# A change to a kernel

A Trainium2 kernel in Tile. Each change is traced through the code before it is run; then its result is given, and at the end why.

## The inputs

From the reference program:

~~~python
D_MODEL = 1024
BATCH = 1
SEQ = 512
DEPTH = 2
A_HEADS = 4
A_HEAD_DIM = 256
A_WIDTH = A_HEADS * A_HEAD_DIM
A_CHUNK = 64
CONV_WIDTH = 4
B_GROUPS = 4
B_GROUP_DIM = 256
B_WIDTH = B_GROUPS * B_GROUP_DIM
POOL_WINDOWS = (2, 4, 8, 16)
C_HEADS = 16
C_HEAD_DIM = 64
C_WIDTH = C_HEADS * C_HEAD_DIM
KV_RANK = 256
IDX_HEADS = 4
IDX_DIM = 64
TOP_K_MAX = 256
Q_BLOCK = 128
NUM_BUCKETS = 32
MAX_DISTANCE = 128
EPS = 1e-6
N_EVEN = (DEPTH + 1) // 2
N_ODD = DEPTH // 2
EVEN_SPLITS = (A_WIDTH, A_WIDTH, A_WIDTH, A_WIDTH, A_WIDTH, 2 * A_HEADS, B_WIDTH, B_WIDTH)
EVEN_IN = sum(EVEN_SPLITS)
ODD_SPLITS = (C_WIDTH, KV_RANK, IDX_HEADS * IDX_DIM, IDX_DIM, IDX_HEADS, C_WIDTH)
ODD_IN = sum(ODD_SPLITS)
kernel_name = 'hybrid_mlstm_pool_dsa_gated'
_drawn_inputs = setup_inputs
def setup_inputs(seed: int = 0) -> dict:
    key = jax.random.key(seed)
    ks = jax.random.split(key, 20)
    nrm = jax.random.normal
    f32 = jnp.float32
    b_i = 0.1 * nrm(ks[4], (N_EVEN, A_HEADS), f32)
    b_f = jnp.linspace(3.0, 6.0, A_HEADS, dtype=f32)[None] + 0.1 * nrm(ks[5], (N_EVEN, A_HEADS), f32)
    return {
        'x': nrm(ks[0], (BATCH, SEQ, D_MODEL), f32),
        'e_norm': 1.0 + 0.02 * nrm(ks[1], (N_EVEN, D_MODEL), f32),
        'e_w_in': nrm(ks[2], (N_EVEN, D_MODEL, EVEN_IN), f32) * D_MODEL ** -0.5,
        'e_conv': nrm(ks[3], (N_EVEN, CONV_WIDTH, 2 * A_WIDTH), f32) * CONV_WIDTH ** -0.5,
        'e_b_if': jnp.concatenate([b_i, b_f], axis=-1),
        'e_g_head': 1.0 + 0.02 * nrm(ks[6], (N_EVEN, A_HEADS, A_HEAD_DIM), f32),
        'e_w_pool': nrm(ks[7], (N_EVEN, B_GROUPS, B_GROUP_DIM, B_GROUP_DIM), f32) * B_GROUP_DIM ** -0.5,
        'e_s_pool': 1.0 + 0.02 * nrm(ks[8], (N_EVEN, B_WIDTH), f32),
        'e_w_out': nrm(ks[9], (N_EVEN, A_WIDTH + B_WIDTH, D_MODEL), f32) * (A_WIDTH + B_WIDTH) ** -0.5,
        'o_norm': 1.0 + 0.02 * nrm(ks[10], (N_ODD, D_MODEL), f32),
        'o_w_in': nrm(ks[11], (N_ODD, D_MODEL, ODD_IN), f32) * D_MODEL ** -0.5,
        'o_g_kv': 1.0 + 0.02 * nrm(ks[12], (N_ODD, KV_RANK), f32),
        'o_w_uk': nrm(ks[13], (N_ODD, KV_RANK, C_WIDTH), f32) * KV_RANK ** -0.5,
        'o_w_uv': nrm(ks[14], (N_ODD, KV_RANK, C_WIDTH), f32) * KV_RANK ** -0.5,
        'o_g_q': 1.0 + 0.02 * nrm(ks[15], (N_ODD, C_HEAD_DIM), f32),
        'o_g_k': 1.0 + 0.02 * nrm(ks[16], (N_ODD, C_HEAD_DIM), f32),
        'o_w_out': nrm(ks[17], (N_ODD, C_WIDTH, D_MODEL), f32) * C_WIDTH ** -0.5,
        'rel_bias': 0.5 * nrm(ks[18], (NUM_BUCKETS, C_HEADS), f32),
    }
def setup_inputs(seed=0):
    import zlib
    import numpy as np
    out = dict(_drawn_inputs(seed))
    spreads = {}
    factors = {'e_norm': 2.727,
     'e_g_head': 5.667,
     'e_s_pool': 6.663,
     'o_norm': 5.295,
     'o_g_kv': 8.0,
     'o_g_q': 8.0,
     'o_g_k': 8.0}
    for name, (base, spread) in spreads.items():
        noise = np.random.default_rng([zlib.crc32(name.encode()), seed]).standard_normal(out[name].shape)
        drawn = base * np.exp(spread * noise) if base else spread * noise
        out[name] = __import__('jax').numpy.asarray(drawn.astype(out[name].dtype))
    for name, factor in factors.items():
        out[name] = (out[name] * factor).astype(out[name].dtype)
    return out
~~~

## The kernel

This version passes the check below.

~~~python
import math
from contextlib import ExitStack
import concourse.bass as bass
import concourse.tile as tile
from concourse import mybir
from concourse._compat import with_exitstack
F32 = mybir.dt.float32
F32R = mybir.dt.float32r
AF = mybir.ActivationFunctionType
ALU = mybir.AluOpType
AX = mybir.AxisListType
S = 512
D = 1024
NT = 4
NK = 8
EPS = 1e-6
BIG = 1e30
MARK = -3e38
O_IDENT, O_TRI, O_SMASK, O_TMASK, O_RC, O_SEL = 0, 128, 256, 384, 896, 912
N_CONST = 912 + 512
def shape_constants():
    import numpy as np
    c = np.zeros((128, N_CONST), np.float32)
    i = np.arange(128)
    c[:, O_IDENT:O_IDENT + 128] = np.eye(128)
    c[:, O_TRI:O_TRI + 128] = i[:, None] <= i[None, :]
    c[:, O_SMASK:O_SMASK + 128] = np.where(i[:, None] <= i[None, :], 0.0, -BIG)
    c[:, O_TMASK + 384:O_TMASK + 512] = np.where(i[:, None] >= i[None, :], 0.0, -BIG)
    c[:, O_RC:O_RC + 16] = 1.0 / np.arange(1, 17)
    for h in range(4):
        c[h, O_SEL + h * 128:O_SEL + (h + 1) * 128] = -1.0
    dist = np.maximum(255 - np.arange(384), 0)
    large = 16 + (np.log(np.maximum(dist, 1) / 16.0) / math.log(8.0) * 16).astype(np.int32)
    bucket = np.where(dist < 16, dist, np.minimum(large, 31))
    onehot = np.zeros((32, 384), np.float32)
    onehot[bucket, np.arange(384)] = 1.0
    return c, onehot
@with_exitstack
def trunk(ctx: ExitStack, tc: tile.TileContext, a: dict, out: bass.AP):
    nc = tc.nc
    V, A, G, T = nc.vector, nc.scalar, nc.gpsimd, nc.tensor
    per = ctx.enter_context(tc.tile_pool(name="per", bufs=1))
    wp = ctx.enter_context(tc.tile_pool(name="wp", bufs=3))
    sm = ctx.enter_context(tc.tile_pool(name="sm", bufs=2))
    PSUM = bass.MemoryType.PSUM
    ps = {}
    ps_pools = ExitStack()
    def psum_pools(**banks):
        ps_pools.close()
        ps.clear()
        for n, b in banks.items():
            ps[n] = ps_pools.enter_context(tc.tile_pool(name="ps_" + n, bufs=b, space=PSUM))
    ctx.callback(ps_pools.close)
    psum_pools(mm=4, bg=4)
    def bank(n):
        return ps[n].tile([128, 512], F32, name=n)
    def mm():
        return bank("mm")
    dr = ctx.enter_context(tc.tile_pool(name="dr", bufs=1, space=bass.MemoryType.DRAM))
    def bg():
        return bank("bg")
    cst = per.tile([128, N_CONST], F32, name="cst")
    nc.sync.dma_start(cst, a["consts"])
    ident = cst[:, O_IDENT:O_IDENT + 128]
    tri = cst[:, O_TRI:O_TRI + 128]
    smask = cst[:, O_SMASK:O_SMASK + 128]
    tmask = cst[:, O_TMASK:O_TMASK + 512]
    rc = cst[:, O_RC:O_RC + 16]
    def bcast_rows(name, n):
        t = per.tile([128, n], F32, name="b_" + name)
        src = a[name]
        G.dma_start(t, bass.AP(tensor=src.tensor, offset=src.offset, ap=[[0, 128], [1, n]]))
        return t
    def load_small(name, shape):
        t = per.tile(shape, F32, name="s_" + name)
        G.dma_start(t, a[name])
        return t
    norm_pool = ExitStack()
    nm = norm_pool.enter_context(tc.tile_pool(name="nm", bufs=1))
    g_bc = nm.tile([128, D], F32, name="g_bc")
    def load_g(name):
        src = a[name]
        nc.sync.dma_start(g_bc, bass.AP(tensor=src.tensor, offset=src.offset, ap=[[0, 128], [1, D]]))
    ones = per.tile([128, 128], F32, name="ones")
    V.memset(ones, 1.0)
    mhalf = per.tile([128, 16], F32, name="mhalf")
    V.memset(mhalf, -0.5)
    def sub_f32r(dst, src, h):
        V.tensor_tensor(dst, src, h.bitcast(F32), op=ALU.subtract)
    def split(h, l, src):
        A.copy(h, src)
        sub_f32r(l, src, h)
    def inv_rms(dst, ss, n):
        V.tensor_scalar(ss, ss, EPS, None, op0=ALU.add)
        G.tensor_tensor(dst, ss, mhalf[:, :n], op=ALU.pow)
    def wtile(shape, loads):
        n = math.prod(shape)
        raw = wp.tile([128, 1024], F32, name="raw")
        wh = wp.tile([128, 1024], F32R, name="wh")
        wl = wp.tile([128, 1024], F32R, name="wl")
        def view(t):
            t = t[:, :n]
            if len(shape) == 2:
                t = t.rearrange("p (x y) -> p x y", x=shape[0])
            return t
        for sl, src in loads:
            nc.sync.dma_start(view(raw)[:, sl[0], sl[1]], src)
        split(wh[:, :n], wl[:, :n], raw[:, :n])
        return view(wh), view(wl)
    ALL = slice(None)
    def wrows(w, r0, nk, c0, n):
        return w[r0:r0 + 128 * nk, c0:c0 + n].rearrange("(k p) c -> p k c", p=128)
    def dense_tok(act, ks, cols, evac, groups=(range(NT),), alloc=None):
        n = sum(x[2] for x in cols)
        step = min(1024 // n, len(ks))
        ws = {}
        for tts in groups:
            acc = {t: alloc(t) if alloc else mm() for t in tts}
            for k0 in range(0, len(ks), step):
                kk = ks[k0:k0 + step]
                if k0 not in ws:
                    loads, off = [], 0
                    for w, c0, m in cols:
                        loads.append(((ALL, slice(off, off + m)), wrows(w, 128 * kk[0], len(kk), c0, m)))
                        off += m
                    ws[k0] = wtile([len(kk), n], loads)
                wh, wl = ws[k0]
                for t in tts:
                    for j, k in enumerate(kk):
                        ah, al = act(k)
                        ts = slice(128 * t, 128 * t + 128)
                        first, last = (k0 + j == 0), (k0 + j == len(ks) - 1)
                        T.matmul(acc[t][:, :n], ah[:, ts], wh[:, j], start=first, stop=False)
                        T.matmul(acc[t][:, :n], ah[:, ts], wl[:, j], start=False, stop=False)
                        T.matmul(acc[t][:, :n], al[:, ts], wh[:, j], start=False, stop=last)
                    if k0 + step >= len(ks):
                        evac(t, acc[t])
    def dense_ch(act, cols, evac):
        loads, off = [], 0
        for w, c0, m in cols:
            loads.append(((ALL, slice(off, off + m)), wrows(w, 0, NK, c0, m)))
            off += m
        wh, wl = wtile([NK, 128], loads)
        ps = mm()
        for k in range(NK):
            ah, al = act(k)
            T.matmul(ps, wh[:, k], ah, start=(k == 0), stop=False)
            T.matmul(ps, wh[:, k], al, start=False, stop=False)
            T.matmul(ps, wl[:, k], ah, start=False, stop=(k == NK - 1))
        evac(ps)
    y_h = per.tile([128, 8, S], F32R, name="y_h")
    y_l = per.tile([128, 8, S], F32R, name="y_l")
    xn_h = per.tile([128, NK, S], F32R, name="xn_h")
    xn_l = per.tile([128, NK, S], F32R, name="xn_l")
    xn = lambda k: (xn_h[:, k], xn_l[:, k])
    def norm_tile(x, t):
        xs = nm.tile([128, D], F32, name="n_xs")
        ss = sm.tile([128, 1], F32, name="n_ss")
        r = sm.tile([128, 1], F32, name="n_r")
        A.activation(xs, x, AF.Square, scale=1.0 / 32, accum_out=ss)
        inv_rms(r, ss, 1)
        V.scalar_tensor_tensor(xs, x, r, g_bc, op0=ALU.mult, op1=ALU.mult)
        ts = slice(128 * t, 128 * t + 128)
        for k0 in (0, 4):
            pt = bg().rearrange("p (a b) -> p a b", a=4)
            for k in range(4):
                T.transpose(pt[:, k], xs[:, 128 * (k0 + k):128 * (k0 + k + 1)], ident)
            split(xn_h[:, k0:k0 + 4, ts], xn_l[:, k0:k0 + 4, ts], pt)
    xv = a["x"].rearrange("b (t p) c -> p (b t) c", p=128)
    load_g("e_norm")
    with tc.tile_pool(name="xt", bufs=4) as xp:
        for t in range(NT):
            xt = xp.tile([128, D], F32, name="xt")
            nc.sync.dma_start(xt, xv[:, t])
            norm_tile(xt, t)
    x_mid = dr.tile([NT, 128, D], F32, name="x_mid")
    x_one = dr.tile([NT, 128, D], F32, name="x_one")
    lines = dr.tile([16, 128, 384], F32, name="lines")
    def bias_lines():
        with tc.tile_pool(name="pr", bufs=1) as pr_:
            rb = pr_.tile([32, 16], F32, name="rb")
            rb31 = pr_.tile([32, 16], F32, name="rb31")
            oneh = pr_.tile([32, 384], F32, name="oneh")
            G.dma_start(rb, a["rel_bias"])
            G.dma_start(oneh, a["onehot"])
            src = a["rel_bias"]
            G.dma_start(rb31, bass.AP(tensor=src.tensor, offset=src.offset + 31 * 16, ap=[[0, 32], [1, 16]]))
            V.tensor_tensor(rb, rb, rb31, op=ALU.subtract)
            p = bg()
            T.matmul(p[0:16, 0:384], rb, oneh, start=True, stop=True)
            lsb = pr_.tile([16, 384], F32, name="lsb")
            A.copy(lsb, p[0:16, 0:384])
            G.dma_start(lines, lsb[:, None, :].to_broadcast([16, 128, 384]))
    w_in, w_out = a["e_w_in"], a["e_w_out"]
    with ExitStack() as l0:
        pv = l0.enter_context(tc.tile_pool(name="pv", bufs=1))
        bif = bcast_rows("e_b_if", 8)
        conv = load_small("conv", [128, 16, 4])
        spool = load_small("spool", [128, 8])
        v_h = pv.tile([128, NT, 2, 258], F32R, name="v_h")
        v_l = pv.tile([128, NT, 2, 258], F32R, name="v_l")
        zb4 = pv.tile([128, NT, 2, 2], F32, name="zb4")
        V.memset(zb4, 0.0)
        V.memset(zb4[:, :, :, 0], 1.0)
        A.copy(v_h[:, :, :, 256:258], zb4)
        V.memset(zb4[:, :, :, 0], 0.0)
        V.tensor_copy(v_l[:, :, :, 256:258], zb4)
        gt = pv.tile([128, NT, 8], F32, name="gt")
        a_tok = pv.tile([128, NT, 4], F32, name="a_tok")
        e_negm = pv.tile([128, NT, 4], F32, name="e_negm")
        m_row = pv.tile([4, S], F32, name="m_row")
        def tok_v(h, with_gates=False):
            e = h % 2
            def ev(t, ps):
                split(v_h[:, t, e, 0:256], v_l[:, t, e, 0:256], ps[:, 0:256])
                if with_gates:
                    V.tensor_tensor(gt[:, t], ps[:, 256:264], bif, op=ALU.add)
            dense_tok(xn, range(NK), [(w_in, 2048 + 256 * h, 256)] + ([(w_in, 5120, 8)] if with_gates else []), ev)
        def gate_chain():
            with tc.tile_pool(name="pg", bufs=1) as pg:
                f = gt[:, :, 4:8]
                nf = pg.tile([128, NT, 4], F32, name="nf")
                lf = pg.tile([128, NT, 4], F32, name="lf")
                V.scalar_tensor_tensor(nf, f, -1.0, f, op0=ALU.mult, op1=ALU.min)
                A.activation(nf, nf, AF.Exp)
                A.activation(nf, nf, AF.Ln, bias=ones[:, 0:1])
                V.scalar_tensor_tensor(lf, f, 0.0, nf, op0=ALU.min, op1=ALU.subtract)
                pb = bg()
                for t in range(NT):
                    o = pb[:, 4 * t:4 * t + 4]
                    for j in range(t + 1):
                        T.matmul(o, tri if j == t else ones, lf[:, j], start=(j == 0), stop=(j == t))
                b = pg.tile([128, NT, 4], F32, name="b_cum")
                V.tensor_copy(b, pb[:, 0:16].rearrange("p (t h) -> p t h", t=NT))
                V.tensor_tensor(a_tok, gt[:, :, 0:4], b, op=ALU.subtract)
                pa = bg()
                for t in range(NT):
                    T.transpose(pa[0:4, 128 * t:128 * t + 128], a_tok[:, t], ident)
                a_row = pg.tile([4, S], F32, name="a_row")
                V.tensor_copy(a_row, pa[0:4, :])
                V.tensor_tensor_scan(m_row, a_row, a_row, 0.0, ALU.max, ALU.max)
                pm = bg()
                for t in range(NT):
                    T.transpose(pm[:, 4 * t:4 * t + 4], m_row[:, 128 * t:128 * t + 128], ident[0:4, 0:4])
                V.tensor_tensor(b, b, pm[:, 0:16].rearrange("p (t h) -> p t h", t=NT), op=ALU.add)
                A.activation(e_negm, b, AF.Exp, scale=-1.0)
        tok_v(0, True)
        tok_v(1)
        gate_chain()
        bias_lines()
        with tc.tile_pool(name="p0b", bufs=2) as pb_:
            ub = [pb_.tile([128, 16 + S], F32, name=f"ub{i}", bufs=1) for i in range(2)]
            for i in range(2):
                V.memset(ub[i][:, 0:16], 0.0)
            for g in range(4):
                win = 2 << g
                pl_h = pb_.tile([128, 2, S], F32R, name="pl_h")
                pl_l = pb_.tile([128, 2, S], F32R, name="pl_l")
                for c in range(2):
                    u = ub[c]
                    def ev_u(ps):
                        A.copy(u[:, 16:], ps)
                        s, d = u, 1
                        while d < win:
                            s2 = pb_.tile([128, 16 + S], F32, name="ws", bufs=3)
                            G.tensor_tensor(s2[:, 2 * d - 1:], s[:, 2 * d - 1:], s[:, d - 1:16 + S - d], op=ALU.add)
                            s, d = s2, 2 * d
                        pl = pb_.tile([128, S], F32, name="pl")
                        V.scalar_tensor_tensor(pl, s[:, 16:], 1.0 / win, u[:, 16:], op0=ALU.mult, op1=ALU.subtract)
                        n = win - 1
                        tmp = pb_.tile([128, 16], F32, name="pfix")
                        G.tensor_tensor(tmp[:, :n], s[:, 16:16 + n], rc[:, :n], op=ALU.mult)
                        G.tensor_tensor(pl[:, :n], tmp[:, :n], u[:, 16:16 + n], op=ALU.subtract)
                        split(pl_h[:, c], pl_l[:, c], pl)
                    dense_ch(xn, [(w_in, 5128 + 256 * g + 128 * c, 128)], ev_u)
                sz = pb_.tile([128, 2, S], F32, name="sz")
                for c in range(2):
                    dense_ch(xn, [(w_in, 6152 + 256 * g + 128 * c, 128)],
                             lambda ps: A.activation(sz[:, c], ps, AF.Silu))
                wh, wl = wtile([2, 256], [((ALL, ALL), a["e_w_pool"][g].rearrange("(k p) c -> p k c", p=128))])
                for c in range(2):
                    p = bg()
                    cs = slice(128 * c, 128 * c + 128)
                    for k in range(2):
                        T.matmul(p, wh[:, k, cs], pl_h[:, k], start=(k == 0), stop=False)
                        T.matmul(p, wh[:, k, cs], pl_l[:, k], start=False, stop=False)
                        T.matmul(p, wl[:, k, cs], pl_h[:, k], start=False, stop=(k == 1))
                    yb = pb_.tile([128, S], F32, name="yb")
                    V.scalar_tensor_tensor(yb, p, spool[:, 2 * g + c:2 * g + c + 1], sz[:, c],
                                           op0=ALU.mult, op1=ALU.mult)
                    split(y_h[:, 2 * g + c], y_l[:, 2 * g + c], yb)
        with ExitStack() as la:
            p0 = la.enter_context(tc.tile_pool(name="p0a", bufs=1))
            t0 = la.enter_context(tc.tile_pool(name="t0a", bufs=2))
            gz, so, qT, kT, W = {}, {}, {}, {}, {}
            def tok_o(pr):
                so[pr] = p0.tile([128, NT, 512], F32, name="so")
                dense_tok(xn, range(NK), [(w_in, 3072 + 512 * pr, 512)],
                          lambda t, ps: A.activation(so[pr][:, t], ps, AF.Sigmoid))
            def tok_z(pr):
                gz[pr] = p0.tile([128, NT, 512], F32, name="gz")
                gh = p0.tile([128, 512], F32, name="gh")
                src = a["e_g_head"]
                G.dma_start(gh, bass.AP(tensor=src.tensor, offset=src.offset + 512 * pr, ap=[[0, 128], [1, 512]]))
                def ev(t, ps):
                    A.activation(gz[pr][:, t], ps, AF.Silu)
                    G.tensor_tensor(gz[pr][:, t], gz[pr][:, t], gh, op=ALU.mult)
                dense_tok(xn, range(NK), [(w_in, 4096 + 512 * pr, 512)], ev)
            def conv_proj(is_k, h):
                th = p0.tile([128, 2, S], F32R, name="k_h" if is_k else "q_h")
                tl = p0.tile([128, 2, S], F32R, name="k_l" if is_k else "q_l")
                for c in range(2):
                    ch = 1024 * is_k + 256 * h + 128 * c
                    def ev(ps):
                        w = conv[:, ch // 128]
                        u = t0.tile([128, S], F32, name="cv", tag="cv")
                        A.activation(u, ps, AF.Copy, scale=w[:, 3:4])
                        for j in (1, 2, 3):
                            V.scalar_tensor_tensor(u[:, j:], ps[:, :S - j], w[:, 3 - j:4 - j], u[:, j:],
                                                   op0=ALU.mult, op1=ALU.add)
                        A.activation(u, u, AF.Silu)
                        split(th[:, c], tl[:, c], u)
                    dense_ch(xn, [(w_in, ch, 128)], ev)
                return th, tl
            def weights(h):
                (qh, ql), (kh, kl) = qT[h], kT[h]
                pn = bg()
                T.matmul(pn, cst[0:4, O_SEL + 128 * h:O_SEL + 128 * h + 128], m_row, start=True, stop=True)
                md = t0.tile([128, NT, 128], F32, name="md", bufs=1)
                V.tensor_tensor(md, pn.rearrange("p (t s) -> p t s", t=NT),
                                smask[:, None, :].to_broadcast([128, NT, 128]), op=ALU.add)
                es = []
                for j in range(NT):
                    n = S - 128 * j
                    e = t0.tile([128, n], F32, name=f"e{j}", bufs=1)
                    es.append(e)
                    bias = a_tok[:, j, h:h + 1]
                    A.activation(e[:, 0:128], md[:, j], AF.Exp, bias=bias)
                    if n > 128:
                        A.activation(e[:, 128:], pn[:, 128 * j + 128:], AF.Exp, bias=bias)
                W[h] = []
                for j in range(NT):
                    n = S - 128 * j
                    m = max(n, 256)
                    lo = S - m
                    p = bg()
                    ks = slice(128 * j, 128 * j + 128)
                    for c in range(2):
                        T.matmul(p[:, lo:], kh[:, c, ks], qh[:, c, lo:], start=(c == 0), stop=False)
                        T.matmul(p[:, lo:], kh[:, c, ks], ql[:, c, lo:], start=False, stop=False)
                        T.matmul(p[:, lo:], kl[:, c, ks], qh[:, c, lo:], start=False, stop=(c == 1))
                    w = es[j]
                    V.scalar_tensor_tensor(w, p[:, S - n:], 1.0 / 16, w, op0=ALU.mult, op1=ALU.mult)
                    wh = t0.tile([128, n], F32R, name=f"w{j}h")
                    wl = t0.tile([128, n], F32R, name=f"w{j}l")
                    split(wh, wl, w)
                    W[h].append((wh, wl))
            def readout(h):
                pr, e = divmod(h, 2)
                cs = slice(256 * e, 256 * e + 256)
                ss = t0.tile([128, NT], F32, name="h_ss")
                for t in range(NT):
                    p = bg()
                    for j in range(t + 1):
                        ts = slice(128 * (t - j), 128 * (t - j) + 128)
                        wh, wl = W[h][j]
                        T.matmul(p[:, 0:258], wh[:, ts], v_h[:, j, e], start=(j == 0), stop=False)
                        T.matmul(p[:, 0:258], wh[:, ts], v_l[:, j, e], start=False, stop=False)
                        T.matmul(p[:, 0:258], wl[:, ts], v_h[:, j, e], start=False, stop=(j == t))
                    den = t0.tile([128, 1], F32, name="den")
                    V.tensor_scalar(den, p[:, 256:257], -1.0, e_negm[:, t, h:h + 1], op0=ALU.mult, op1=ALU.max)
                    V.tensor_scalar(den, p[:, 256:257], den, None, op0=ALU.max)
                    V.reciprocal(den, den)
                    o = so[pr][:, t, cs]
                    V.scalar_tensor_tensor(o, p[:, 0:256], den, o, op0=ALU.mult, op1=ALU.mult)
                    sq = t0.tile([128, 256], F32, name="h_sq", tag="cv")
                    A.activation(sq, o, AF.Square, scale=1.0 / 16, accum_out=ss[:, t:t + 1])
                r = t0.tile([128, NT], F32, name="h_r")
                inv_rms(r, ss, NT)
                for t in range(NT):
                    o = so[pr][:, t, cs]
                    V.scalar_tensor_tensor(o, o, r[:, t:t + 1], gz[pr][:, t, cs], op0=ALU.mult, op1=ALU.mult)
            def e_out_b():
                for hf in range(2):
                    def ev(t, ps):
                        cs = slice(512 * hf, 512 * hf + 512)
                        xr = t0.tile([128, 512], F32, name="xr", tag="cv")
                        nc.sync.dma_start(xr, xv[:, t, cs])
                        V.tensor_tensor(xr, ps, xr, op=ALU.add)
                        nc.sync.dma_start(x_mid[t, :, cs], xr)
                    dense_tok(lambda k: (y_h[:, k - 8], y_l[:, k - 8]), range(8, 16), [(w_out, 512 * hf, 512)], ev)
            ya = {}
            def ya_transpose(pr):
                for c in range(4):
                    p = bg()
                    for t in range(NT):
                        T.transpose(p[:, 128 * t:128 * t + 128], so[pr][:, t, 128 * c:128 * c + 128], ident)
                    split(ya[0][:, 4 * pr + c], ya[1][:, 4 * pr + c], p)
            tok_o(0)
            e_out_b()
            ya[0] = y_h
            ya[1] = y_l
            tok_z(0)
            for h in (0, 1):
                qT[h] = conv_proj(0, h)
                kT[h] = conv_proj(1, h)
                weights(h)
                readout(h)
            ya_transpose(0)
            for h in (2, 3):
                qT[h] = conv_proj(0, h)
                kT[h] = conv_proj(1, h)
                weights(h)
            tok_v(2)
            tok_v(3)
            tok_o(1)
            tok_z(1)
            readout(2)
            readout(3)
            ya_transpose(1)
    load_g("o_norm")
    with tc.tile_pool(name="px", bufs=1) as px:
        x_res = px.tile([128, NT, D], F32, name="x_res")
        for t in range(NT):
            nc.sync.dma_start(x_res[:, t], x_mid[t])
        for hf in range(2):
            def ev(t, ps):
                xs = x_res[:, t, 512 * hf:512 * hf + 512]
                V.tensor_tensor(xs, ps, xs, op=ALU.add)
                if hf == 1:
                    nc.sync.dma_start(x_one[t], x_res[:, t])
                    norm_tile(x_res[:, t], t)
            dense_tok(lambda k: (y_h[:, k], y_l[:, k]), range(8), [(w_out, 512 * hf, 512)], ev)
    norm_pool.close()
    w_in, w_out = a["o_w_in"], a["o_w_out"]
    w_uk, w_uv = a["o_w_uk"], a["o_w_uv"]
    psum_pools(mm=2, bg=1, qk=2, tr=2, po=1)
    both = lambda t: bank(("mm", "qk", "mm", "qk")[t])
    p1 = ctx.enter_context(tc.tile_pool(name="p1", bufs=1))
    t1 = ctx.enter_context(tc.tile_pool(name="t1", bufs=2))
    gkv = bcast_rows("o_g_kv", 256)
    gq8 = load_small("gq", [128, 1])
    gk = load_small("gk", [128, 1])
    V.tensor_scalar(gq8, gq8, 0.125, None, op0=ALU.mult)
    ckv_h = p1.tile([128, 2, S], F32R, name="ckv_h")
    ckv_l = p1.tile([128, 2, S], F32R, name="ckv_l")
    wi = p1.tile([128, NT, 4], F32, name="wi")
    def ev_ckv(t, ps):
        A.activation(wi[:, t], ps[:, 256:260], AF.Copy, scale=1.0 / 16)
        sq = t1.tile([128, 256], F32, name="c_sq", tag="q_sq")
        ss = t1.tile([128, 1], F32, name="c_ss")
        r = t1.tile([128, 1], F32, name="c_r")
        A.activation(sq, ps[:, 0:256], AF.Square, scale=1.0 / 16, accum_out=ss)
        inv_rms(r, ss, 1)
        V.scalar_tensor_tensor(sq, ps[:, 0:256], r, gkv, op0=ALU.mult, op1=ALU.mult)
        p = bg()[:, 0:256].rearrange("p (c t) -> p c t", c=2)
        for c in range(2):
            T.transpose(p[:, c], sq[:, 128 * c:128 * c + 128], ident)
        ts = slice(128 * t, 128 * t + 128)
        split(ckv_h[:, :, ts], ckv_l[:, :, ts], p)
    dense_tok(xn, range(NK), [(w_in, 1024, 256), (w_in, 1600, 4)], ev_ckv, alloc=both)
    qi_h = p1.tile([128, 2, S], F32R, name="qi_h", tag="aq_h", bufs=2)
    qi_l = p1.tile([128, 2, S], F32R, name="qi_l", tag="aq_l", bufs=2)
    ki_h = p1.tile([128, S], F32R, name="ki_h", tag="ak_h", bufs=2)
    ki_l = p1.tile([128, S], F32R, name="ki_l", tag="ak_l", bufs=2)
    dense_ch(xn, [(w_in, 1536, 64), (w_in, 1536, 64)], lambda ps: split(ki_h, ki_l, ps))
    for j in range(2):
        dense_ch(xn, [(w_in, 1280 + 128 * j, 128)], lambda ps: split(qi_h[:, j], qi_l[:, j], ps))
    smk = {0: tmask[:, 384:512]}
    sel = {}
    def scores(i):
        n = 128 * (i + 1)
        qs = slice(128 * i, 128 * i + 128)
        acc = sel[i] = p1.tile([128, n], F32, name=f"sel{i}")
        for h in range(4):
            p = bank("qk")
            e, c = 64 * (h % 2), h // 2
            es = slice(e, e + 64)
            T.matmul(p[:, :n], qi_h[es, c, qs], ki_h[es, :n], start=True, stop=False)
            T.matmul(p[:, :n], qi_h[es, c, qs], ki_l[es, :n], start=False, stop=False)
            T.matmul(p[:, :n], qi_l[es, c, qs], ki_h[es, :n], start=False, stop=True)
            rl = t1.tile([128, 512], F32, name="relu", tag="cb")
            A.activation(rl[:, :n], p[:, :n], AF.Relu)
            V.scalar_tensor_tensor(acc, rl[:, :n], wi[:, i, h:h + 1], tmask[:, 512 - n:] if h == 0 else acc,
                                   op0=ALU.mult, op1=ALU.add)
    def select(i):
        acc = sel[i]
        m8 = t1.tile([128, 8], F32, name="m8")
        for _ in range(16):
            V.max(m8, acc)
            V.match_replace(acc, m8, acc, MARK)
        V.tensor_scalar(acc, acc, MARK, -BIG, op0=ALU.not_equal, op1=ALU.mult)
        smk[i] = acc
    Q = {}
    GR = ((0, 1), (2, 3))
    def head_norm(dst_h, dst_l, gain):
        qn = {}
        def ev(t, ps):
            src = ps[:, 0:256].rearrange("p (h c) -> p h c", h=4)
            sq = t1.tile([128, 4, 64], F32, name="q_sq", tag="q_sq")
            ss = t1.tile([128, 4], F32, name="q_ss")
            r = t1.tile([128, 4], F32, name="q_r")
            A.activation(sq, src, AF.Square, scale=0.125)
            V.tensor_reduce(ss, sq, axis=AX.X, op=ALU.add)
            inv_rms(r, ss, 4)
            qn[t] = q = t1.tile([128, 4, 64], F32, name="q_n", bufs=4)
            V.tensor_tensor(q, src, r[:, :, None].to_broadcast([128, 4, 64]), op=ALU.mult)
            if t % 2 == 0:
                return
            p = bg().rearrange("p (c t) -> p c t", c=2)
            for c in range(2):
                for u in (t - 1, t):
                    T.transpose(p[:, c, 128 * (u - t + 1):128 * (u - t + 2)], qn[u][:, 2 * c:2 * c + 2], ident)
            ts = slice(128 * t - 128, 128 * t + 128)
            A.activation(dst_h[:, :, ts], p, AF.Copy, scale=gain)
            V.scalar_tensor_tensor(dst_l[:, :, ts], p, gain, dst_h[:, :, ts].bitcast(F32),
                                   op0=ALU.mult, op1=ALU.subtract)
        return ev
    def project(c):
        q_h = p1.tile([128, 2, S], F32R, name="aq_h", tag="aq_h", bufs=2)
        q_l = p1.tile([128, 2, S], F32R, name="aq_l", tag="aq_l", bufs=2)
        k_h = p1.tile([128, 2, S], F32R, name="ak_h", tag="ak_h", bufs=2)
        k_l = p1.tile([128, 2, S], F32R, name="ak_l", tag="ak_l", bufs=2)
        v_h = p1.tile([128, NT, 256], F32R, name="av_h", tag="av_h", bufs=2)
        v_l = p1.tile([128, NT, 256], F32R, name="av_l", tag="av_l", bufs=2)
        z = p1.tile([128, 2, S], F32, name="az", tag="az", bufs=2)
        ck = lambda k: (ckv_h[:, k], ckv_l[:, k])
        dense_tok(xn, range(NK), [(w_in, 256 * c, 256)], head_norm(q_h, q_l, gq8), GR)
        dense_tok(ck, range(2), [(w_uk, 256 * c, 256)], head_norm(k_h, k_l, gk), GR)
        dense_tok(ck, range(2), [(w_uv, 256 * c, 256)],
                  lambda t, ps: split(v_h[:, t], v_l[:, t], ps[:, 0:256]), GR)
        for j in range(2):
            dense_ch(xn, [(w_in, 1604 + 256 * c + 128 * j, 128)],
                     lambda ps: A.activation(z[:, j], ps, AF.Silu))
        bias = p1.tile([128, 4, 256], F32, name="abias", tag="abias", bufs=1)
        for e in range(4):
            ap = lines[4 * c + e]
            G.dma_start(bias[:, e], bass.AP(tensor=ap.tensor, offset=ap.offset + 127, ap=[[383, 128], [1, 256]]))
        Q[c] = (q_h, q_l, k_h, k_l, v_h, v_l, z, bias)
    def attend(c, i):
        q_h, q_l, k_h, k_l, v_h, v_l, z, bias = Q[c]
        n = 128 * (i + 1)
        nn = max(n, 256)
        qs = slice(128 * i, 128 * i + 128)
        lo = max(n - 256, 0)
        for pr in range(2):
            probs = []
            for e in range(2):
                hd = 2 * pr + e
                es = slice(64 * e, 64 * e + 64)
                p = bank("qk")
                T.matmul(p[:, :nn], q_h[es, pr, qs], k_h[es, pr, :nn], start=True, stop=False)
                T.matmul(p[:, :nn], q_h[es, pr, qs], k_l[es, pr, :nn], start=False, stop=False)
                T.matmul(p[:, :nn], q_l[es, pr, qs], k_h[es, pr, :nn], start=False, stop=True)
                cb = t1.tile([128, 512], F32, name="cb", tag="cb")
                if lo:
                    G.tensor_copy(cb[:, :lo], smk[i][:, :lo])
                G.tensor_tensor(cb[:, lo:n], smk[i][:, lo:n], bias[:, hd, 256 - (n - lo):], op=ALU.add)
                lg = t1.tile([128, 512], F32, name="lg", tag="lg", bufs=4)
                st = t1.tile([128, 4], F32, name="st", bufs=4)
                V.tensor_tensor_reduce(out=lg[:, :n], in0=p[:, :n], in1=cb[:, :n], scale=-1.0, scalar=3e38,
                                       op0=ALU.add, op1=ALU.min, accum_out=st[:, 0:1])
                A.activation(lg[:, :n], lg[:, :n], AF.Exp, scale=-1.0, bias=st[:, 0:1], accum_out=st[:, 1:2])
                V.reciprocal(st[:, 2:3], st[:, 1:2])
                V.tensor_scalar(lg[:, :n], lg[:, :n], st[:, 2:3], None, op0=ALU.mult)
                probs.append(lg)
            po = bank("po")
            for s0 in range(0, i + 1, 2):
                ss = range(s0, min(s0 + 2, i + 1))
                p = bank("tr")
                for s in ss:
                    for e in range(2):
                        T.transpose(p[:, 256 * (s - s0) + 128 * e:256 * (s - s0) + 128 * e + 128],
                                    probs[e][:, 128 * s:128 * s + 128], ident)
                m = 256 * len(ss)
                pt_h = t1.tile([128, 512], F32R, name="pt_h", bufs=2)
                pt_l = t1.tile([128, 512], F32R, name="pt_l", bufs=2)
                split(pt_h[:, :m], pt_l[:, :m], p[:, :m])
                for s in ss:
                    cs = slice(128 * pr, 128 * pr + 128)
                    ps = slice(256 * (s - s0), 256 * (s - s0) + 256)
                    T.matmul(po[:, :256], v_h[:, s, cs], pt_h[:, ps], start=(s == 0), stop=False)
                    T.matmul(po[:, :256], v_l[:, s, cs], pt_h[:, ps], start=False, stop=False)
                    T.matmul(po[:, :256], v_h[:, s, cs], pt_l[:, ps], start=False, stop=(s == i))
            y = t1.tile([128, 128], F32, name="y")
            for e in range(2):
                es = slice(64 * e, 64 * e + 64)
                V.tensor_tensor(y[es], po[es, 128 * e:128 * e + 128], z[es, pr, qs], op=ALU.mult)
            split(y_h[:, 2 * c + pr, qs], y_l[:, 2 * c + pr, qs], y)
    for i in (1, 2, 3):
        scores(i)
    project(0)
    for i in range(NT):
        if i < 3:
            select(i + 1)
        attend(0, i)
    for c in range(1, 4):
        project(c)
        for i in range(NT):
            attend(c, i)
    ov = out.rearrange("b (t p) c -> p (b t) c", p=128)
    for hf in range(2):
        def ev(t, ps):
            cs = slice(512 * hf, 512 * hf + 512)
            o = t1.tile([128, 512], F32, name="o_sb", tag="lg", bufs=4)
            nc.sync.dma_start(o, x_one[t, :, cs])
            V.tensor_tensor(o, ps, o, op=ALU.add)
            nc.sync.dma_start(ov[:, t, cs], o)
        dense_tok(lambda k: (y_h[:, k], y_l[:, k]), range(8), [(w_out, 512 * hf, 512)], ev, alloc=both)
def layout(inputs):
    import numpy as np
    f = lambda n: np.ascontiguousarray(np.asarray(inputs[n]))
    r = {n: f(n) for n in ("x", "rel_bias")}
    for n in ("e_norm", "e_w_in", "e_b_if", "e_g_head", "e_w_pool", "e_w_out",
              "o_norm", "o_w_in", "o_g_kv", "o_w_uk", "o_w_uv", "o_w_out"):
        r[n] = np.ascontiguousarray(f(n)[0])
    r["conv"] = np.ascontiguousarray(f("e_conv")[0].reshape(4, 16, 128).transpose(2, 1, 0))
    r["spool"] = np.ascontiguousarray(f("e_s_pool")[0].reshape(8, 128).T)
    for n, m in (("gq", "o_g_q"), ("gk", "o_g_k")):
        g = f(m)[0]
        r[n] = np.ascontiguousarray(np.concatenate([g, g])[:, None])
    r["consts"], r["onehot"] = shape_constants()
    return r
def kernel(**inputs):
    import concourse.bacc as _bacc
    from concourse.bass_utils import run_bass_kernel_spmd as _run
    nc = _bacc.Bacc("TRN2", target_bir_lowering=False, num_devices=1)
    host = layout(inputs)
    arrays, aps = {}, {}
    for name, arr in host.items():
        arrays[f"in_{name}_dram"] = arr
        aps[name] = nc.dram_tensor(f"in_{name}_dram", arr.shape, mybir.dt.from_np(arr.dtype),
                                   kind="ExternalInput").ap()
    out = nc.dram_tensor("out_0_dram", (1, S, D), F32, kind="ExternalOutput").ap()
    with tile.TileContext(nc) as tc:
        trunk(tc, aps, out)
    r = _run(nc, [arrays], core_ids=[0])
    return r.results[0]["out_0_dram"]
~~~

## The check

Each version is built for the chip and then run in the instruction-level simulator with its race detector on. The run must end, and the outputs must be finite and agree with the reference within bounds. A version can fail by a data race, a semaphore race, a deadlock, NaN or inf, wrong values, a read of memory that it has not written, or a refusal by the build. The simulator fills memory that was never written with NaN and refuses most reads of bytes that still belong to an earlier tile. Tile gives a tile its slot at its first write; tiles of one tag take their slots in the order in which the code first writes them, while other ready work may be reordered; a deadlock over slots is found when the kernel is built. The race detector takes semaphore waits and drains, with what follows from them, as order. Queue order serves between TensorE's matmuls and transposes, except in the row-tile case below; on another engine it does not order a compute instruction's write after an earlier compute instruction's read, whatever the distance. It also counts as data races, when nothing orders them, two engines on one PSUM bank and 32-partition quadrant, reads included; two matmuls from different row tiles of one tiling mode into one bank and quadrant; and two Pool instructions in which different Q7 cores both read or both write the same 16 partitions, the cores being counted from each operand's start partition. A wait on an engine's compute instruction covers its earlier compute instructions. Most reads of SBUF or PSUM bytes last written under another tensor's name are refused, padding included.

## Change 1, to the kernel above

~~~diff
--- before.py
+++ after.py
@@ -16,8 +16,8 @@
 EPS = 1e-6
 BIG = 1e30
 MARK = -3e38
-O_IDENT, O_TRI, O_SMASK, O_TMASK, O_RC, O_SEL = 0, 128, 256, 384, 896, 912
-N_CONST = 912 + 512
+O_IDENT, O_TMASK, O_RC, O_TRI, O_SMASK, O_SEL = 0, 128, 640, 656, 784, 912
+N_CONST, N_KEEP = 912 + 512, 656
 def shape_constants():
     import numpy as np
     c = np.zeros((128, N_CONST), np.float32)
@@ -59,21 +59,18 @@
     dr = ctx.enter_context(tc.tile_pool(name="dr", bufs=1, space=bass.MemoryType.DRAM))
     def bg():
         return bank("bg")
-    cst = per.tile([128, N_CONST], F32, name="cst")
-    nc.sync.dma_start(cst, a["consts"])
+    cst = per.tile([128, N_KEEP], F32, name="cst")
     ident = cst[:, O_IDENT:O_IDENT + 128]
-    tri = cst[:, O_TRI:O_TRI + 128]
-    smask = cst[:, O_SMASK:O_SMASK + 128]
     tmask = cst[:, O_TMASK:O_TMASK + 512]
     rc = cst[:, O_RC:O_RC + 16]
     def bcast_rows(name, n):
         t = per.tile([128, n], F32, name="b_" + name)
         src = a[name]
-        G.dma_start(t, bass.AP(tensor=src.tensor, offset=src.offset, ap=[[0, 128], [1, n]]))
+        nc.sync.dma_start(t, bass.AP(tensor=src.tensor, offset=src.offset, ap=[[0, 128], [1, n]]))
         return t
     def load_small(name, shape):
         t = per.tile(shape, F32, name="s_" + name)
-        G.dma_start(t, a[name])
+        nc.sync.dma_start(t, a[name])
         return t
     norm_pool = ExitStack()
     nm = norm_pool.enter_context(tc.tile_pool(name="nm", bufs=1))
@@ -90,12 +87,12 @@
     def split(h, l, src):
         A.copy(h, src)
         sub_f32r(l, src, h)
-    def inv_rms(dst, ss, n):
-        V.tensor_scalar(ss, ss, EPS, None, op0=ALU.add)
+    def inv_rms(dst, ss, n, eps=EPS):
+        V.tensor_scalar(ss, ss, eps, None, op0=ALU.add)
         G.tensor_tensor(dst, ss, mhalf[:, :n], op=ALU.pow)
     def wtile(shape, loads):
         n = math.prod(shape)
-        raw = wp.tile([128, 1024], F32, name="raw")
+        raw = wp.tile([128, 1024], F32, name="raw", bufs=2)
         wh = wp.tile([128, 1024], F32R, name="wh")
         wl = wp.tile([128, 1024], F32R, name="wl")
         def view(t):
@@ -167,11 +164,13 @@
                 T.transpose(pt[:, k], xs[:, 128 * (k0 + k):128 * (k0 + k + 1)], ident)
             split(xn_h[:, k0:k0 + 4, ts], xn_l[:, k0:k0 + 4, ts], pt)
     xv = a["x"].rearrange("b (t p) c -> p (b t) c", p=128)
-    load_g("e_norm")
     with tc.tile_pool(name="xt", bufs=4) as xp:
         for t in range(NT):
             xt = xp.tile([128, D], F32, name="xt")
             nc.sync.dma_start(xt, xv[:, t])
+            if t == 0:
+                load_g("e_norm")
+                nc.sync.dma_start(cst, a["consts"][:, 0:N_KEEP])
             norm_tile(xt, t)
     x_mid = dr.tile([NT, 128, D], F32, name="x_mid")
     x_one = dr.tile([NT, 128, D], F32, name="x_one")
@@ -181,19 +180,24 @@
             rb = pr_.tile([32, 16], F32, name="rb")
             rb31 = pr_.tile([32, 16], F32, name="rb31")
             oneh = pr_.tile([32, 384], F32, name="oneh")
-            G.dma_start(rb, a["rel_bias"])
-            G.dma_start(oneh, a["onehot"])
+            nc.sync.dma_start(rb, a["rel_bias"])
+            nc.sync.dma_start(oneh, a["onehot"])
             src = a["rel_bias"]
-            G.dma_start(rb31, bass.AP(tensor=src.tensor, offset=src.offset + 31 * 16, ap=[[0, 32], [1, 16]]))
+            nc.sync.dma_start(rb31, bass.AP(tensor=src.tensor, offset=src.offset + 31 * 16, ap=[[0, 32], [1, 16]]))
             V.tensor_tensor(rb, rb, rb31, op=ALU.subtract)
             p = bg()
             T.matmul(p[0:16, 0:384], rb, oneh, start=True, stop=True)
             lsb = pr_.tile([16, 384], F32, name="lsb")
             A.copy(lsb, p[0:16, 0:384])
-            G.dma_start(lines, lsb[:, None, :].to_broadcast([16, 128, 384]))
+            for h in range(16):
+                nc.sync.dma_start(lines[h], lsb[h:h + 1, None, :].to_broadcast([1, 128, 384]))
     w_in, w_out = a["e_w_in"], a["e_w_out"]
     with ExitStack() as l0:
         pv = l0.enter_context(tc.tile_pool(name="pv", bufs=1))
+        cst0 = pv.tile([128, N_CONST - N_KEEP], F32, name="cst0")
+        nc.sync.dma_start(cst0, a["consts"][:, N_KEEP:])
+        tri = cst0[:, O_TRI - N_KEEP:O_TRI - N_KEEP + 128]
+        smask = cst0[:, O_SMASK - N_KEEP:O_SMASK - N_KEEP + 128]
         bif = bcast_rows("e_b_if", 8)
         conv = load_small("conv", [128, 16, 4])
         spool = load_small("spool", [128, 8])
@@ -226,12 +230,15 @@
                 A.activation(nf, nf, AF.Ln, bias=ones[:, 0:1])
                 V.scalar_tensor_tensor(lf, f, 0.0, nf, op0=ALU.min, op1=ALU.subtract)
                 pb = bg()
-                for t in range(NT):
-                    o = pb[:, 4 * t:4 * t + 4]
-                    for j in range(t + 1):
-                        T.matmul(o, tri if j == t else ones, lf[:, j], start=(j == 0), stop=(j == t))
-                b = pg.tile([128, NT, 4], F32, name="b_cum")
-                V.tensor_copy(b, pb[:, 0:16].rearrange("p (t h) -> p t h", t=NT))
+                T.matmul(pb[:, 0:16], tri, lf.rearrange("p t h -> p (t h)"), start=True, stop=True)
+                T.matmul(pb[:, 16:32], ones, lf.rearrange("p t h -> p (t h)"), start=True, stop=True)
+                b = pg.tile([128, 2, NT, 4], F32, name="b_cum")
+                V.tensor_copy(b, pb[:, 0:32].rearrange("p (a t h) -> p a t h", a=2, t=NT))
+                tot, b = b[:, 1], b[:, 0]
+                for t in range(1, NT):
+                    if t > 1:
+                        V.tensor_tensor(tot[:, t - 1], tot[:, t - 1], tot[:, t - 2], op=ALU.add)
+                    V.tensor_tensor(b[:, t], b[:, t], tot[:, t - 1], op=ALU.add)
                 V.tensor_tensor(a_tok, gt[:, :, 0:4], b, op=ALU.subtract)
                 pa = bg()
                 for t in range(NT):
@@ -301,7 +308,7 @@
                 gz[pr] = p0.tile([128, NT, 512], F32, name="gz")
                 gh = p0.tile([128, 512], F32, name="gh")
                 src = a["e_g_head"]
-                G.dma_start(gh, bass.AP(tensor=src.tensor, offset=src.offset + 512 * pr, ap=[[0, 128], [1, 512]]))
+                nc.sync.dma_start(gh, bass.AP(tensor=src.tensor, offset=src.offset + 512 * pr, ap=[[0, 128], [1, 512]]))
                 def ev(t, ps):
                     A.activation(gz[pr][:, t], ps, AF.Silu)
                     G.tensor_tensor(gz[pr][:, t], gz[pr][:, t], gh, op=ALU.mult)
@@ -325,7 +332,7 @@
             def weights(h):
                 (qh, ql), (kh, kl) = qT[h], kT[h]
                 pn = bg()
-                T.matmul(pn, cst[0:4, O_SEL + 128 * h:O_SEL + 128 * h + 128], m_row, start=True, stop=True)
+                T.matmul(pn, cst0[0:4, O_SEL - N_KEEP + 128 * h:O_SEL - N_KEEP + 128 * h + 128], m_row, start=True, stop=True)
                 md = t0.tile([128, NT, 128], F32, name="md", bufs=1)
                 V.tensor_tensor(md, pn.rearrange("p (t s) -> p t s", t=NT),
                                 smask[:, None, :].to_broadcast([128, NT, 128]), op=ALU.add)
@@ -439,9 +446,8 @@
     p1 = ctx.enter_context(tc.tile_pool(name="p1", bufs=1))
     t1 = ctx.enter_context(tc.tile_pool(name="t1", bufs=2))
     gkv = bcast_rows("o_g_kv", 256)
-    gq8 = load_small("gq", [128, 1])
+    gq = load_small("gq", [128, 1])
     gk = load_small("gk", [128, 1])
-    V.tensor_scalar(gq8, gq8, 0.125, None, op0=ALU.mult)
     ckv_h = p1.tile([128, 2, S], F32R, name="ckv_h")
     ckv_l = p1.tile([128, 2, S], F32R, name="ckv_l")
     wi = p1.tile([128, NT, 4], F32, name="wi")
@@ -493,16 +499,16 @@
         smk[i] = acc
     Q = {}
     GR = ((0, 1), (2, 3))
-    def head_norm(dst_h, dst_l, gain):
+    def head_norm(dst_h, dst_l, gain, unit):
         qn = {}
         def ev(t, ps):
             src = ps[:, 0:256].rearrange("p (h c) -> p h c", h=4)
             sq = t1.tile([128, 4, 64], F32, name="q_sq", tag="q_sq")
             ss = t1.tile([128, 4], F32, name="q_ss")
             r = t1.tile([128, 4], F32, name="q_r")
-            A.activation(sq, src, AF.Square, scale=0.125)
+            A.activation(sq, src, AF.Square, scale=unit)
             V.tensor_reduce(ss, sq, axis=AX.X, op=ALU.add)
-            inv_rms(r, ss, 4)
+            inv_rms(r, ss, 4, EPS * 64 * unit * unit)
             qn[t] = q = t1.tile([128, 4, 64], F32, name="q_n", bufs=4)
             V.tensor_tensor(q, src, r[:, :, None].to_broadcast([128, 4, 64]), op=ALU.mult)
             if t % 2 == 0:
@@ -525,17 +531,17 @@
         v_l = p1.tile([128, NT, 256], F32R, name="av_l", tag="av_l", bufs=2)
         z = p1.tile([128, 2, S], F32, name="az", tag="az", bufs=2)
         ck = lambda k: (ckv_h[:, k], ckv_l[:, k])
-        dense_tok(xn, range(NK), [(w_in, 256 * c, 256)], head_norm(q_h, q_l, gq8), GR)
-        dense_tok(ck, range(2), [(w_uk, 256 * c, 256)], head_norm(k_h, k_l, gk), GR)
+        dense_tok(xn, range(NK), [(w_in, 256 * c, 256)], head_norm(q_h, q_l, gq, 1.0), GR)
+        dense_tok(ck, range(2), [(w_uk, 256 * c, 256)], head_norm(k_h, k_l, gk, 0.125), GR)
         dense_tok(ck, range(2), [(w_uv, 256 * c, 256)],
                   lambda t, ps: split(v_h[:, t], v_l[:, t], ps[:, 0:256]), GR)
         for j in range(2):
             dense_ch(xn, [(w_in, 1604 + 256 * c + 128 * j, 128)],
                      lambda ps: A.activation(z[:, j], ps, AF.Silu))
-        bias = p1.tile([128, 4, 256], F32, name="abias", tag="abias", bufs=1)
+        bias = p1.tile([128, 4, 256], F32, name="abias", tag="abias", bufs=2)
         for e in range(4):
             ap = lines[4 * c + e]
-            G.dma_start(bias[:, e], bass.AP(tensor=ap.tensor, offset=ap.offset + 127, ap=[[383, 128], [1, 256]]))
+            nc.sync.dma_start(bias[:, e], bass.AP(tensor=ap.tensor, offset=ap.offset + 127, ap=[[383, 128], [1, 256]]))
         Q[c] = (q_h, q_l, k_h, k_l, v_h, v_l, z, bias)
     def attend(c, i):
         q_h, q_l, k_h, k_l, v_h, v_l, z, bias = Q[c]
@@ -590,11 +596,18 @@
     for i in (1, 2, 3):
         scores(i)
     project(0)
-    for i in range(NT):
-        if i < 3:
-            select(i + 1)
-        attend(0, i)
-    for c in range(1, 4):
+    select(1)
+    attend(0, 0)
+    attend(0, 1)
+    project(1)
+    select(2)
+    attend(0, 2)
+    for i in (0, 1, 2):
+        attend(1, i)
+    select(3)
+    attend(0, 3)
+    attend(1, 3)
+    for c in (2, 3):
         project(c)
         for i in range(NT):
             attend(c, i)
~~~

### Trace

1. The hunks in order.
 - Constants: new offsets O_TMASK=128, O_RC=640, O_TRI=656, O_SMASK=784, O_SEL=912, and N_KEEP=656.
 - `cst` shrinks to 656 columns. `tri` and `smask` leave it. The `bcast_rows` and `load_small` loads move from Pool to SP.
 - `inv_rms` gains `eps`. Tag `raw` gets `bufs=2`.
 - `load_g` and the `cst` load move behind the first `xt` load.
 - `bias_lines`: its loads move to SP, and the one write of `lines` becomes 16 writes.
 - `cst0` [128, 768] in pool `pv` takes tri, smask and the selectors.
 - `gate_chain`: ten small matmuls become two, plus vector adds.
 - `gh` load on SP; `weights` reads `cst0`.
 - `gq8` becomes `gq` with no 0.125. `head_norm` gains `unit`.
 - `abias` gets two slots, loaded from SP.
 - The order of `select`, `attend` and `project(1)` changes.

2. Constant layout: do the fields overlap or leave the two tiles? ident is 0..128, tmask 128..640, rc 640..656, tri 656..784, smask 784..912, sel 912..1424. `shape_constants` writes by name, so the host array follows. The `cst0` indices are tri 0..128, smask 128..256 and selectors 256+128h. For h=3 the last runs 640..768, and the tile has 1424-656=768 columns. The ranges meet exactly.

3. First write of `cst`: is ident read earlier? The slices are taken at trace time without reading. The load stands in trip t=0 before `norm_tile(xt, t)`, whose transposes are the first reads of ident. `g_bc` is also written there before `V.scalar_tensor_tensor(xs, x, r, g_bc, ...)`. `rc` is read in the pool branch, and `tmask` in layer 1. All come later.

4. `cst0` lifetime: `pv` belongs to `l0`. `tri` is read in `gate_chain`, while `smask` and the selectors are read in `weights`; both run inside `with ExitStack() as l0`. Layer 1 uses only ident and tmask. No reader is left outside the scope.

5. Space: `per` loses 768*4=3072 bytes per partition, `pv` gains 3072, and `raw` loses one slot of 4096. `b_cum` grows by 64 bytes. In layer 1 `abias` gains 4*256*4=4096 bytes against 3072+4096 given back. Neither phase grows.

6. `raw` with two slots: could `wtile` stall for ever? Each raw tile is last read by its own `split`, which depends only on its loads and on the wh and wl slots. Those slots stay at three. In `dense_tok` with n=256, step=min(4, 8)=4, so `ws` holds two pairs across the GR groups, which fits three. The third raw load waits for the first split, which is earlier in the code.

7. `lines` writes: trip h reads `lsb[h:h+1, None, :].to_broadcast([1, 128, 384])`, one partition repeated with step 0, and writes `lines[h]`, 128 rows of 384. Both sides have 49152 elements, and the source carries a leading 1. Is that an illegal shape? The integer index yields [128, 384] while the source is [1, 128, 384]; the builder's comparison code is not printed, so a refusal is not shown by these lines. The slowest non-1 dimension is 128 on both sides, so the DMA splits over 16 engines, with 8 rows each plus completion, far below the descriptor bound in the Trainium skill (DMA: Bandwidth & Descriptors). There is no cast, so SP may issue it. No destination element is named twice, and heads 0, 7 and 15 fill disjoint regions.

8. Read side of `lines`: `offset + 127` with [[383,128],[1,256]] ends at 127+127*383+255=49023, inside the head's 49152. Each bias load therefore depends on exactly one of the 16 writes. Tile follows the DRAM tile's accesses, and completion is waited on by semaphore. Moving the loads to SP adds no reliance on queue order.

9. Gate matmuls: `lf` is [128, 4, 4] contiguous, so "p t h -> p (t h)" is 16 columns. The first matmul writes 0:16, the second 16:32 of the same bank, both start and stop. Does the second `start` spoil the first? The Trainium skill's PSUM page says first_mm clears written-bits over the bank and not data; the first group is already complete and receives no further accumulation. Both use the full 128 rows, so no differing row tiles meet. The copy reads 0:32, all written.

10. Cumulative sum: `tot, b = b[:, 1], b[:, 0]` evaluates the right side first, so both views are of the one tile. t=1: b1 += tot0. t=2: tot1 += tot0, then b2 += tot1. t=3: tot2 += tot1, giving tot0+tot1+tot2, then b3 += tot2. The old code summed ones-matmuls for j<t plus tri for j=t, the same quantity. Output equals in0 element for element in each add, and Tile places the waits between dependent vector instructions. Later uses of `b` keep shape [128, 4, 4].

11. Query scaling: unit=1.0 gives ss=sum(x²), and eps=64·EPS, so r=(64(mean+EPS))^-0.5, which is one eighth of the inverse rms. That supplies the 0.125 removed from the gain. For keys unit=0.125 gives ss=mean and eps=EPS·64/64=EPS. `gq` goes unmodified into `scale=gain` and into the low part, so both halves agree.

12. New order in layer 1: are masks ready? attend(0,0) uses smk[0], the tmask slice. select(1) precedes attend(0,1), select(2) precedes attend(0,2) and attend(1,2), and select(3) precedes attend(0,3) and attend(1,3). Each selection runs once. Heads groups 0 and 1 each visit i=0..3, and 2 and 3 follow in the loop.

13. Slots for the overlap of c=0 and c=1: tag `aq_h` has two, first written as qi_h, then c=0, then c=1. The third takes qi_h's slot, whose last reader is scores(3), before `project(0)`. The same holds for `aq_l`, `ak_h` and `ak_l`. `av_h`, `av_l`, `az` and now `abias` hold c=0 and c=1 in their two slots. With one `abias` slot, project(1) would wait on attend(0,3) while standing before it; the added slot closes that. project(2) needs c=0's slots, freed by attend(0,3), which is earlier. PSUM tags `mm`, `qk`, `tr`, `po` and `bg` are released within each call.

14. SP queue: can a moved load block an earlier need? `gh` in tok_z(1) waits for the readers of tok_z(0), all earlier in code. Every slot wait found points backward, so no cycle forms. The broadcast loads are plain float32 copies, legal on SP.

15. Weighing: offsets, sums, scaling, masks and slots all close. The riskiest access is the early `project(1)` with its bias tile, closed by `tag="abias", bufs=2`. What stays unproved is the leading 1 in the `lines` DMA source. The forecast is a pass.

Verdict before the run: it passes the check (chance of passing: 88 in 100).

### Result

The version passed the check.

## Why change 1 passed

A near version deadlocked:

~~~text
DeadlockException: Deadlock detected!
Tile abias_5219 (needed by I-5220, InstDMACopy from kernel.py::538) is waiting for a slot of tag 'abias' (without tag= or offset=, a tile's tag is its name) of pool 'p1' (bufs=1); all of that tag's slots are held by abias_4651.
Tile qk_5412 (needed by I-5413, InstMatmult from kernel.py::552) is waiting for a slot of tag 'qk' (without tag= or offset=, a tile's tag is its name) of pool 'ps_qk' (bufs=2); all of that tag's slots are held by qk_5372, qk_5384.
[cut]
~~~

From that version to this one (the hunks that bear on the fault; 14 others are left out):

~~~diff
--- before.py
+++ after.py
@@ -533,8 +539,8 @@
             dense_ch(xn, [(w_in, 1604 + 256 * c + 128 * j, 128)],
                      lambda ps: A.activation(z[:, j], ps, AF.Silu))
-        bias = p1.tile([128, 4, 256], F32, name="abias", tag="abias", bufs=1)
+        bias = p1.tile([128, 4, 256], F32, name="abias", tag="abias", bufs=2)
         for e in range(4):
             ap = lines[4 * c + e]
-            G.dma_start(bias[:, e], bass.AP(tensor=ap.tensor, offset=ap.offset + 127, ap=[[383, 128], [1, 256]]))
+            nc.sync.dma_start(bias[:, e], bass.AP(tensor=ap.tensor, offset=ap.offset + 127, ap=[[383, 128], [1, 256]]))
         Q[c] = (q_h, q_l, k_h, k_l, v_h, v_l, z, bias)
     def attend(c, i):
~~~

The riskiest point is `project(1)` moved ahead of `attend(0, 2)` and `attend(0, 3)`, which still read group 0's bias tile. Two bias tiles are then live at once, and `tag="abias", bufs=2` holds both.

The near version has the same order with `bufs=1`, and the message says `abias_5219` waits for `abias_4651`, likely group 1's tile behind group 0's. That slot frees only after `attend(0, 3)`.

A `bank("qk")` tile frees after `V.tensor_tensor_reduce` has read it together with `cb`, and `cb` is built from `bias`. The matmuls into it need no bias, so group 1's `attend(1, 0)` can fill both `qk` banks and then hold them, waiting for its bias. The message names them: `qk_5412` waits for `qk_5372` and `qk_5384`, likely group 1's pair. One tag is first written in code order, so `attend(0, 3)` gets no bank before them, never finishes, and never frees the bias slot: a cycle.

The deciding rule, slots by first write in code order, is the check's; the slots held come from the message. In the passing kernel before the change, `bufs=1` was safe because all of `attend(0, i)` stood before `project(1)`. The near version yields no program, so nothing reaches a chip.

The trace in hindsight. The forecast was right. Step 13 decided it: it saw that with one slot "project(1) would wait on attend(0,3) while standing before it", and that the second slot closes this. It did not follow the wait on through the `qk` banks, which the message shows. Step 7 left open whether the builder accepts the leading 1 in the `lines` source, its comparison code being unprinted; the pass settles that for the build and the simulator.

To carry over. When a producer call is moved ahead of the last readers of the previous tile of its tag, count the tiles live at once against `bufs`, and follow the wait through the PSUM banks that later calls would hold.
